# A change to a kernel

A Trainium2 kernel in Tile. Each change is traced through the code before it is run; then its result is given, and at the end why.

## The inputs

From the reference program:

~~~python
D_MODEL = 1024
BATCH = 1
SEQ = 512
DEPTH = 2
DEC_BATCH = 1
DEC_SEQ = 64
PAST_LEN = 512
CHUNK = 64
Q_BLOCK = 128
N_AB_LAYERS = (DEPTH + 1) // 2
N_SB_LAYERS = DEPTH // 2
N_SUB = 3
DN_HEADS = 8
DN_DK = 64
DN_DV = 64
DN_WIDTH = DN_HEADS * DN_DK
DN_CONV = 4
SC_WIDTH = D_MODEL // 2
SC_CONV = 3
AB_PROJ = 3 * DN_WIDTH + DN_HEADS * DN_DV + 2 * DN_HEADS + 3 * SC_WIDTH
AB_OUT = DN_HEADS * DN_DV + SC_WIDTH
SB_HEADS = 16
SB_DH = D_MODEL // SB_HEADS
SB_WIDTH = SB_HEADS * SB_DH
D_FF = 2816
NORM_EPS = 1e-6
kernel_name = 'hybrid_gdn_shortconv_stickbreak_stream_step'
~~~

The reference program's inputs, by name, type and shape:

~~~text
x_prompt: float32 [1, 512, 1024]
x_sample: float32 [1, 64, 1024]
c_prompt: float32 [1, 1024]
c_sample: float32 [1, 1024]
state_delta: float32 [1, 1, 8, 64, 64]
state_qkv_conv: float32 [1, 1, 3, 1536]
state_sconv: float32 [1, 1, 2, 512]
cache_k: float32 [1, 1, 16, 512, 64]
cache_v: float32 [1, 1, 16, 512, 64]
norm_g: float32 [2, 3, 1024]
ada_w: float32 [2, 1024, 9216]
ada_b: float32 [2, 9216]
ff_w_in: float32 [2, 2, 1024, 5632]
ff_w_out: float32 [2, 2, 2816, 1024]
ab_w_in: float32 [1, 1024, 3600]
ab_conv_qkv: float32 [1, 4, 1536]
dn_A_log: float32 [1, 8]
dn_dt_bias: float32 [1, 8]
dn_norm_g: float32 [1, 64]
sc_conv: float32 [1, 3, 512]
ab_w_out: float32 [1, 1024, 1024]
sb_w_qkv: float32 [1, 1024, 3072]
sb_w_out: float32 [1, 1024, 1024]
final_g: float32 [1024]
~~~

## The kernel

This version passes the check below. Parts that the changes do not touch are left out, as marked.

~~~python
from contextlib import ExitStack
import concourse.bass as bass
import concourse.tile as tile
from concourse import mybir
from concourse._compat import with_exitstack
import concourse._compat as _compat
def _warn_once_fixed(msg, *args, **kwargs):
    kwargs.pop("level", None)
    pass
_compat.warn_once_per_call_stack = _warn_once_fixed
_compat.log.warn_once_per_call_stack = _warn_once_fixed
try:
# ... lines 13 to 21 left out
OP = mybir.AluOpType
AX = mybir.AxisListType
P = 128
NT = 576
# ... lines 26 to 28 left out
D = 1024
FF = 2816
CHUNKS = ((0, 8), (8, 8), (16, 6))
EPS = 1e-6
LOV = (2, 5)
AHEAD = 3
LAG = 2
# ... lines 36 to 41 stand in the diff
        n = max(1, len(tiles) // 2)
        out.append([tiles[:n], tiles[n:]] if len(tiles) > 1 else [tiles])
    def ffn(f):
        for j0, nj in CHUNKS:
# ... lines 46 to 48 left out
            for ms in outs(nj):
# ... lines 50 to 70 left out
    for ks in SBO:
        for ms in outs(len(ks)):
# ... lines 73 to 75 left out
MIX0 = [("ab", "k0"), ("q0", "v0"), ("k1", "q1"), ("v1", "z0"), ("C0", "x0"), ("k2", "q2"), ("v2", "z1"), ("B0", "z2"),
        ("C1", "x1"), ("k3", "q3"), ("v3", "z3"), ("C2", "x2"), ("B1", "B2"), ("C3", "x3"), ("B3",)]
# ... lines 78 to 81 left out
def blocks(gr):
    return sum(len(t[2]) for t in gr)
def outs(nk):
    n = 2 if nk > 4 else (4 if nk > 2 else 8)
    return [tuple(range(m, m + n)) for m in range(0, 8, n)]
class Model:
# ... lines 88 to 135 stand in the diff
    def __getattr__(self, op):
        real = getattr(self.eng, op)
        def call(*args, **kw):
# ... lines 139 to 146 stand in the diff
    def cost(self, op, out, ins):
        n = Model.size(out)
        ps = any(str(x.space) == bass.MemoryType.PSUM for x in ins + [out])
# ... lines 150 to 175 stand in the diff
    def tile(self, shape, dt, name, bufs=None):
        kw = {"bufs": bufs} if bufs else {}
# ... lines 178 to 186 stand in the diff
    def clock(self):
        return self.m.t["PE"]
    def spawn(self, gen, at=0.0):
        t = [at, gen, False]
        self.tasks.append(t)
        return t
    def _step(self, t):
        self.running = True
        try:
            t[0] = next(t[1])
        except StopIteration:
            t[2] = True
            self.tasks.remove(t)
        self.running = False
    def tick(self):
        if self.running:
# ... lines 203 to 209 stand in the diff
        self.until(lambda: t[2])
# ... lines 211 to 224 stand in the diff
        for g, gr in enumerate(pr):
            grans.append((i, g))
            offs[i, g] = off
            off += P * blocks(gr) * P
    base = Ring(M, ctx.enter_context(tc.tile_pool(name="base", bufs=1)), 1)
# ... lines 230 to 235 stand in the diff
                                            ("PE", nc.tensor)))
    def dma(out, in_, eng="SP"):
        (nc.sync if eng == "SP" else nc.scalar).dma_start(out, in_)
        outs, ins = ([x] if hasattr(x.tensor, "bufs") else [] for x in (out, in_))
# ... lines 240 to 246 stand in the diff
    cm = base.tile([P, 6, P], F32, name="cm")
    XH = base.tile([P, 8, NT], F32R, name="XH")
    XL = base.tile([P, 8, NT], F32R, name="XL")
    mod = base.tile([P, 2, 9, 8, 2], F32, name="mod")
    ones = base.tile([P, P], F32, name="ones")
    V.memset(ones, 1.0)
    dma(small, a["small"])
    ident, Ule, Lgt, Ulb, Lgb, vis = (cm[:, i, :] for i in range(6))
    sm = {}
    c0 = 0
    for n, sh in SMALL:
# ... lines 258 to 265 left out
        sm[n] = v
# ... lines 267 to 276 left out
            t = wst.tile([P, 1024], F32, name="stage")
# ... lines 278 to 340 left out
        ps = {}
# ... lines 342 to 370 left out
        for c1, c2 in ((0.703952253 * 2.38924456, -0.703952253), (1.5 * (1 + d), -0.5 * (1 + d))):
# ... lines 372 to 388 left out
        ps = psum.tile([P, 288], F32, name="a")
        T.matmul(ps, ones, acc[half], start=True, stop=False)
# ... lines 391 to 422 left out
        for c0, c1, g in GROUPS[half]:
# ... lines 424 to 431 left out
    def ada_tile(pool, cb, l, j, kt):
        w = aw.pop((l, j * 8 + kt))
        for g in range(2):
            jk = pool.tile([P, D], BF, name="jk")
            V.scalar_tensor_tensor(jk, w, 1.0, cb[:, g, :], op0=OP.mult, op1=OP.mult,
                                   accum_out=mod[:, l, j, kt, g:g + 1])
# ... lines 438 to 463 left out
        dma(cb, bass.AP(tensor=a["c"].tensor, offset=a["c"].offset, ap=[[0, P], [D, 2], [1, D]]))
# ... lines 465 to 522 left out
    def mixer0(pool, task, npool):
# ... lines 524 to 527 left out
        LgbR = pool.tile([P, P], F32R, name="LgbR")
# ... lines 529 to 532 left out
        gs = pool.tile([P, 2, 4], F32, name="gs")
        cst = pool.tile([P, 12, 2, 3], F32, name="cst")
        sst = pool.tile([P, 4, 2, 2], F32, name="sst")
        prev = {}
        gdn_tasks = []
        def ab_task(ab):
# ... lines 539 to 578 left out
            A.activation(EG, pg, AF.Exp)
            for i, src in enumerate((beta, EG[:, 0], EG[:, 1])):
                for h in range(2):
                    G.tensor_copy(B9[:, i, :, h:8:2].rearrange("p a n -> p n a"),
                                  src[:, 0:4, h::2])
                    r = slice(h * 64, h * 64 + 64)
                    G.tensor_copy(B9[r, i, :, 8], src[r, 4, h::2])
            for i, src in enumerate((gh, gl)):
                for h in range(2):
                    r = slice(h * 64, h * 64 + 64)
                    G.tensor_copy(gs[r, i], src[r, 4, h::2].bitcast(F32))
            S.spawn(decay_task(0))
        def raw_evac(i, raw, half, ps):
            if half == 0:
                G.memset(raw[:, 0:3], 0.0)
                G.tensor_copy(raw[:, 515:518], sm["sconv_qkv"][:, i])
                A.activation(raw[:, 3:291], ps, AF.Copy)
            else:
                A.activation(raw[:, 291:515], ps[:, 0:224], AF.Copy)
                A.activation(raw[:, 518:582], ps[:, 224:288], AF.Copy)
        def conv(raw, out, w, taps, n):
# ... lines 600 to 606 stand in the diff
                yield S.clock + 300.0
            lock.add(k)
        xs = x.rearrange("p a b -> p (a b)")
        def own(p, name, shape, at):
            if p != 2:
                return pool.tile(shape, F32, name=name, bufs=2)
            n = shape[1] * (shape[2] if len(shape) > 2 else 1)
# ... lines 614 to 621 stand in the diff
                    c = 2 * p + h
                    V.tensor_scalar(rh[:, n], Ule, gh[:, n, c:c + 1].bitcast(F32), None, op0=OP.mult)
                    V.tensor_scalar(rl[:, n], Ule, gl[:, n, c:c + 1].bitcast(F32), None, op0=OP.mult)
                yield M.ready(rh, rl)
                pd = psum.tile([P, 4, P], F32, name="a")
                T.matmul(pd, LgtR, rh, start=True, stop=False)
                T.matmul(pd, LgtR, rl, start=False, stop=True)
                DM[h] = own(p, f"DM{h}", [P, 4, P], 3334 + 512 * h)
                A.activation(DM[h], pd, AF.Exp)
# ... lines 631 to 643 stand in the diff
            nv = own(p, "nv", [P, 4, P], 2822)
            ssq = pool.tile([P, 18], F32, name="ssq")
            sq = t2k(P, 4 * P).rearrange("p (n t) -> p n t", t=P)
            pk = psum.tile([P, 4, P], F32, name="a")
            for n in range(4):
                T.transpose(pk[:, n, :], kq[:, 0, n * P:(n + 1) * P], ident)
            A.activation(ktok, pk, AF.Copy)
            V.tensor_mul(sq, ktok, ktok)
            V.tensor_reduce(ssq[:, 0:8], sq.rearrange("p n (h d) -> p n h d", h=2), axis=AX.X, op=OP.add)
            yield S.clock + 300.0
            pq = psum.tile([P, 4, P], F32, name="a")
            for n in range(4):
                T.transpose(pq[:, n, :], kq[:, 1, n * P:(n + 1) * P], ident)
            sq = t2k(P, 4 * P).rearrange("p (n t) -> p n t", t=P)
            A.activation(sq, pq, AF.Square)
            V.tensor_reduce(ssq[:, 9:17], sq.rearrange("p n (h d) -> p n h d", h=2), axis=AX.X, op=OP.add)
            pt = psum.tile([P, 3, 64], F32, name="a")
            for h, r in enumerate(hs):
# ... lines 662 to 669 stand in the diff
            V.tensor_scalar(ssq, ssq, EPS, None, op0=OP.add)
            rsqrt(ssq, rs, tt)
            nrm = pool.tile([P, 9], F32, name="nrm")
            V.tensor_mul(nrm, ssq[:, 0:9], rs[:, 0:9])
            sc = pool.tile([P, 6, 9], F32, name="sc", bufs=3)
            be, eg, ege = (B9[:, i, p, :] for i in range(3))
            rk, rq = rs[:, 0:9], rs[:, 9:18]
            V.tensor_mul(sc[:, 1], be, rk)
            V.scalar_tensor_tensor(sc[:, 0], sc[:, 1], -1.0, rk, op0=OP.mult, op1=OP.mult)
            V.tensor_mul(sc[:, 2], rk, ege)
            V.tensor_scalar(sc[:, 3], rq, 0.125, None, op0=OP.mult)
            V.tensor_mul(sc[:, 4], sc[:, 3], eg)
            V.tensor_scalar(sc[:, 5], eg, -1.0, None, op0=OP.mult)
            c1, c3, c4, c5, c6, neg = (sc[:, i] for i in range(6))
            yield S.clock + 300.0
            pv = psum.tile([P, 4, P], F32, name="a")
            for n in range(4):
                T.transpose(pv[:, n, :], vt[:, n * P:(n + 1) * P], ident)
            V.tensor_mul(nv.rearrange("p n (h d) -> p (n h) d", h=2), pv.rearrange("p n (h d) -> p (n h) d", h=2),
                         nrm[:, 0:8].unsqueeze(2).to_broadcast([P, 8, 64]))
            V.tensor_scalar(stok[:, 2], stok[:, 2], nrm[:, 8:9], None, op0=OP.mult)
            k3 = ktok.rearrange("p n (h d) -> p (n h) d", h=2)
            G.tensor_mul(k3, k3, c4[:, 0:8].unsqueeze(2).to_broadcast([P, 8, 64]))
            G.tensor_scalar(stok[:, 0], stok[:, 0], c4[:, 8:9], None, op0=OP.mult)
# ... lines 694 to 700 stand in the diff
                    pk = psum.tile([P, 2, 2, P], F32, name="a")
                    for i in range(2):
                        n = n0 + i
                        T.matmul(pk[:, i], kq[hs[h], 0, n * P:(n + 1) * P], kq[hs[h], 0:2, n * P:(n + 1) * P],
                                 start=True, stop=True)
                    for i in range(2):
                        n = n0 + i
                        ci = 2 * n + h
                        V.scalar_tensor_tensor(nat[:, h * 4 + n], pk[:, i, 0], c1[:, ci:ci + 1], DM[h][:, n],
                                               op0=OP.mult, op1=OP.mult)
# ... lines 711 to 819 stand in the diff
            h0, h1 = hs
            yield from take("chunk")
            zst = pool.tile([P, 64], F32, name="zst")
            dma(zst, a["sdelta"][:, p])
            dst = pool.tile([P, 2, 64], F32, name="dst")
            yield M.ready(nat, zst)
            ot = pool.tile([P, 9, 64], F32, name="ot")
            u_s = pool.tile([P, 64], F32, name="us")
            x_s = pool.tile([P, 64], F32, name="xs")
            ps1 = psum.tile([P, 2, 64], F32, name="a")
            for r in hs:
                T.matmul(ps1[r, 0], kq[r, 0, SOFF:CV], zst[r], start=True, stop=True)
                T.matmul(ps1[r, 1], kq[r, 1, SOFF:CV], zst[r], start=True, stop=True)
            V.scalar_tensor_tensor(x_s, ps1[:, 0], neg[:, 8:9], stok[:, 2], op0=OP.mult, op1=OP.add)
            A.activation(ot[:, 8], ps1[:, 1], AF.Copy, scale=c6[:, 8:9])
            Sb = pool.tile([P, P], F32, name="Sb", bufs=2)
            for n in range(4):
                xr = pool.tile([P, 2, 64], F32, name="xr")
                cs = slice(n * P, (n + 1) * P)
                if n:
                    pa = psum.tile([P, 2, 64], F32, name="a")
                    T.matmul(pa, kq[:, 0, cs], Sb, start=True, stop=True)
                    for h in range(2):
                        ci = 2 * n + h
                        V.scalar_tensor_tensor(xr[:, h], pa[:, h], neg[:, ci:ci + 1], nv[:, n, h * 64:h * 64 + 64],
                                               op0=OP.mult, op1=OP.add)
                    pb = psum.tile([P, 2, 64], F32, name="a")
                    T.matmul(pb, kq[:, 1, cs], Sb, start=True, stop=True)
                    for h in range(2):
# ... lines 849 to 854 stand in the diff
                    T.matmul(pu[:, h], nat[:, h * 4 + n], xv[:, h], start=True, stop=True)
                if n == 0:
                    T.matmul(pu[:, 2], nat[:, 8], x_s, start=True, stop=True)
                uu = pool.tile([P, 2, 64], F32, name="uu")
                for h in range(2):
                    ci = 2 * n + h
# ... lines 861 to 867 stand in the diff
                    Sn = pool.tile([P, P], F32, name="Sb", bufs=2)
                    G.memset(Sn[h0, h1], 0.0)
                    G.memset(Sn[h1, h0], 0.0)
                for h, r in enumerate(hs):
                    dst_ap = Sn[r, r] if n < 3 else dst[r, 0]
                    if n:
                        V.scalar_tensor_tensor(dst_ap, Sb[r, r], EG[r, 2, n, 2 * p + h:2 * p + h + 1], pn[r, r],
                                               op0=OP.mult, op1=OP.add)
                    else:
                        V.tensor_copy(dst_ap, pn[r, r])
# ... lines 878 to 883 stand in the diff
                        V.scalar_tensor_tensor(ot[:, ci], po[:, h], c5[:, ci:ci + 1], ot[:, ci], op0=OP.mult, op1=OP.add)
# ... lines 885 to 891 stand in the diff
                        T.matmul(pz[r], stok[r, 0], u_s[r], start=True, stop=True)
                    for h, r in enumerate(hs):
                        V.scalar_tensor_tensor(dst[r, 1], zst[r], EG[r, 2, 4, 2 * p + h:2 * p + h + 1], pz[r],
# ... lines 895 to 897 left out
                yield M.ready(Sb) if n < 3 else S.clock
            dma(o["delta"][:, :, p], dst)
            so = t2k(P, 576).rearrange("p (n t) -> p n t", t=64)
# ... lines 901 to 907 left out
            V.tensor_mul(ot, ot, ro.unsqueeze(2).to_broadcast([P, 9, 64]))
            while p not in zdone:
                yield S.clock + 2000.0
            yield M.ready(ot)
            pt = psum.tile([P, 4, P], F32, name="a")
            for n in range(4):
                T.transpose(pt[:, n, :], ot[:, 2 * n:2 * n + 2], ident)
            V.scalar_tensor_tensor(sy[:, p, 0:NPR], pt.rearrange("p n t -> p (n t)"), sm["dn_g"], sy[:, p, 0:NPR],
                                   op0=OP.mult, op1=OP.mult)
# ... lines 917 to 920 left out
            V.scalar_tensor_tensor(sy[:, p, NPR:NT], pt, sm["dn_g"], sy[:, p, NPR:NT], op0=OP.mult, op1=OP.mult)
        zdone = set()
        raws, conv_in = {}, {}
        def evac_for(names):
            def evac(g, half, ps):
# ... lines 926 to 928 left out
                if nm == "ab":
                    if half == 0:
                        prev["ab"] = pool.tile([P, RAW], F32, name="raw", bufs=4)
                    A.activation(prev["ab"][:64, t0:t1], ps[:64], AF.Copy)
                    if half == 1:
                        prev["abt"] = S.spawn(ab_task(prev["ab"]))
                    return
                i = int(i)
                if c in "kqv":
                    if half == 0:
                        if c == "k":
                            if i == 3:
                                S.until(lambda: len(gdn_tasks) > 0 and gdn_tasks[0][2])
                            if i:
                                S.spawn(decay_task(i))
                            KQ[i] = own(i, "kq", [P, 2, CV], 0)
                        if c == "v":
                            VT[i] = pool.tile([P, RAW], F32, name="raw", bufs=4)[:, :CV]
# ... lines 947 to 949 left out
                    if half == 1:
                        raw = raws.pop(nm)
                        out = {"k": lambda: KQ[i][:, 0], "q": lambda: KQ[i][:, 1], "v": lambda: VT[i]}[c]()
                        G.tensor_copy(cst[:, ti, 0], raw[:, 512:515])
                        G.tensor_copy(cst[:, ti, 1], raw[:, 579:582])
# ... lines 955 to 965 stand in the diff
                        zdone.add(i)
                elif c == "B":
                    if half == 0:
                        bt = pool.tile([P, RAW], F32, name="raw", bufs=4)[:, :NT]
                        conv_in["B", i] = bt
                    A.activation(conv_in["B", i][:, t0:t1], ps, AF.Copy)
                    if half == 1:
                        V.tensor_mul(sy[:, 4 + i], sy[:, 4 + i], conv_in["B", i])
                elif c == "C":
                    if half == 0:
                        conv_in["C"] = pool.tile([P, RAW], F32, name="raw", bufs=4)[:, :NT].rearrange("p (h t) -> p h t", h=2)
                    A.activation(conv_in["C"][:, half], ps, AF.Copy)
                elif c == "x":
                    if half == 0:
                        conv_in["x"] = pool.tile([P, RAW], F32, name="raw", bufs=4)
                        G.memset(conv_in["x"][:, 0:2], 0.0)
                        G.tensor_copy(conv_in["x"][:, 514:516], sm["sconv_sc"][:, i])
# ... lines 983 to 1018 left out
    def mixer1(pool, task, npool):
# ... lines 1020 to 1033 left out
        hs = (slice(0, 64), slice(64, 128))
        def att_pair(p, qf, kf, vf):
# ... lines 1036 to 1113 left out
            def pv(gi):
                po = psum.tile([P, 256], F32, name="a")
# ... lines 1116 to 1182 left out
    with tc.tile_pool(name="ada", bufs=1) as ap, tc.tile_pool(name="ffn", bufs=1) as fp:
# ... lines 1184 to 1208 left out
        cT = ap.tile([P, 8, 2], F32, name="cT")
# ... lines 1210 to 1243 left out
        row = ap.tile([P, D], F32, name="awp", bufs=3)[0:2]
# ... lines 1245 to 1258 left out
        def feed(kt):
# ... lines 1260 to 1265 left out
            if kt == 4:
# ... lines 1267 to 1269 left out
                dma(cm, a["cm"])
        task = feed
        at = S.spawn(ada_task(ap, cb, [(0, j) for j in range(2, 9)], 5600.0))
        task = ffn(0, 0, fp, task, modulated(npool, 0, 1))
        assert at[2]
    with tc.tile_pool(name="m0", bufs=1) as mp:
        mp = Ring(M, mp)
        task = mixer0(mp, task, npool)
    with tc.tile_pool(name="ada", bufs=1) as ap, tc.tile_pool(name="ffn", bufs=1) as fp:
        ap, fp = Ring(M, ap), Ring(M, fp)
        cb = ada_cond(ap)
        at = S.spawn(ada_task(ap, cb, [(1, j) for j in range(9)], 8500.0))
        task = ffn(0, 2, fp, task, modulated(npool, 1, 0))
        task = ffn(1, 0, fp, task, modulated(npool, 1, 1))
        assert at[2]
    with tc.tile_pool(name="m1", bufs=1) as mp:
        mp = Ring(M, mp)
        task = mixer1(mp, task, npool)
    with tc.tile_pool(name="ffn", bufs=1) as fp:
        fp = Ring(M, fp)
        task = ffn(1, 2, fp, task, final)
# ... lines 1291 to 1297 stand in the diff
    from concourse import mybir as _mybir
    from concourse.bass_utils import run_bass_kernel_spmd as _run
    a = {k: _np.asarray(v) for k, v in inputs.items()}
    f32 = _np.float32
    cols = lambda v: v.reshape(-1, P).T
    src = {}
    for f in range(4):
        src["in", f] = a["ff_w_in"][f // 2, f % 2]
        src["out", f] = a["ff_w_out"][f // 2, f % 2]
    src["ab", 0] = a["ab_w_in"][0]
    src["abo", 0] = a["ab_w_out"][0]
    src["sb", 0] = a["sb_w_qkv"][0]
    src["sbo", 0] = a["sb_w_out"][0]
    wab = _np.zeros((D, P), f32)
# ... lines 1312 to 1314 left out
    for pr in plan():
        for gr in pr:
            tiles = []
            for s, f, ks, c in gr:
                w = wab if c == "ab" else src[s, f][:, c:c + P]
                w = w[ks[0] * P:(ks[-1] + 1) * P]
                tiles.append(w.reshape(len(ks), P, P).transpose(1, 0, 2))
            flat.append(_np.concatenate(tiles, axis=1).ravel())
    w = _np.concatenate(flat)
    xall = _np.concatenate([a["x_prompt"][0], a["x_sample"][0]], axis=0)
    xT = xall.T.reshape(8, P, NT).transpose(1, 0, 2)
    ada = a["ada_w"].transpose(0, 2, 1).reshape(2, 72, P, D)
    bc = lambda v: _np.tile(v.reshape(1, -1), (P, 1))
    parts = {
# ... lines 1329 to 1331 left out
        "w_qkv": a["ab_conv_qkv"][0].T.reshape(12, P, 4).transpose(1, 0, 2).reshape(P, -1),
        "w_sc": a["sc_conv"][0].T.reshape(4, P, 3).transpose(1, 0, 2).reshape(P, -1),
        "dn_g": _np.concatenate([a["dn_norm_g"][0], a["dn_norm_g"][0]]).reshape(P, 1),
        "dt_bias": bc(a["dn_dt_bias"][0]),
# ... lines 1336 to 1341 stand in the diff
    small = _np.concatenate([parts[n] for n, _ in SMALL], axis=1)
    i = _np.arange(P)
    r, c = i[:, None], i[None, :]
    same = (r // 64) == (c // 64)
    cm = _np.stack([r == c, r <= c, r > c, (r <= c) & same, (r > c) & same,
                    (c < r % 64) & (c < 64)], axis=1).astype(f32)
    ck = a["cache_k"][0, 0].transpose(0, 2, 1).reshape(8, P, 512)
    cv = a["cache_v"][0, 0].reshape(8, 2, 4, P, 64).transpose(0, 3, 2, 1, 4).reshape(8, P, 4, P)
    arrays = {
        "w": w, "x": xT, "ada": ada, "small": small, "cm": cm, "ck": ck, "cv": cv,
        "c": _np.concatenate([a["c_prompt"], a["c_sample"]], axis=0),
# ... lines 1353 to 1355 left out
    arrays = {k: _np.ascontiguousarray(v) for k, v in arrays.items()}
    outs = {"y": (P, 8, NT), "delta": (P, 2, 4, 64), "qkvconv": (P, 12, 2, 3), "sconv": (P, 4, 2, 2),
            "k": (8, P, NT), "v": (8, P, NT)}
    nc = _bacc.Bacc("TRN2", target_bir_lowering=False, num_devices=1)
    ia = {k: nc.dram_tensor(f"in_{k}", v.shape, _mybir.dt.from_np(v.dtype), kind="ExternalInput").ap()
          for k, v in arrays.items()}
# ... lines 1362 to 1369 left out
    sc = got["sconv"].transpose(2, 3, 1, 0).reshape(2, 2, 512)
    kk = got["k"].reshape(16, 64, NT).transpose(0, 2, 1)
    vv = got["v"].reshape(16, 64, NT).transpose(0, 2, 1)
# ... lines 1373 to 1378 left out
~~~

## The check

Each version is built for the chip and then run in the instruction-level simulator with its race detector on. The run must end, and the outputs must be finite and agree with the reference within bounds. A version can fail by a data race, a semaphore race, a deadlock, NaN or inf, wrong values, a read of memory that it has not written, or a refusal by the build. The simulator fills memory that was never written with NaN and refuses most reads of bytes that still belong to an earlier tile. Tile gives a tile its slot at its first write; tiles of one tag take their slots in the order in which the code first writes them, while other ready work may be reordered; a deadlock over slots is found when the kernel is built. The race detector takes semaphore waits and drains, with what follows from them, as order. Queue order serves between TensorE's matmuls and transposes, except in the row-tile case below; on another engine it does not order a compute instruction's write after an earlier compute instruction's read, whatever the distance. It also counts as data races, when nothing orders them, two engines on one PSUM bank and 32-partition quadrant, reads included; two matmuls from different row tiles of one tiling mode into one bank and quadrant; and two Pool instructions in which different Q7 cores both read or both write the same 16 partitions, the cores being counted from each operand's start partition. A wait on an engine's compute instruction covers its earlier compute instructions. Most reads of SBUF or PSUM bytes last written under another tensor's name are refused, padding included.

## Change 1, to the kernel above

~~~diff
--- before.py
+++ after.py
@@ -36,6 +36,7 @@
 RAW = 582
 CV = 579
 SOFF = 515
+SEM = 200.0
 def plan():
     out = []
     def two(tiles):
@@ -88,48 +89,58 @@
     def __init__(self):
         self.t = {"PE": 0.0, "DVE": 0.0, "ACT": 0.0, "POOL": 0.0, "SP": 0.0, "DMA": 0.0}
         self.w, self.r, self.base, self.ring = {}, {}, {}, {}
+        self.table = None
     @staticmethod
     def region(ap):
         v = ap.ap
         if str(ap.space) == bass.MemoryType.DRAM:
-            return 0, 1 << 40
-        lo = ap.offset % v[0][0]
-        return lo, lo + sum(abs(s) * (n - 1) for s, n in v[1:]) + 1
+            return 0, 1 << 40, 0, 1
+        p, lo = divmod(ap.offset, v[0][0])
+        return lo, lo + sum(abs(s) * (n - 1) for s, n in v[1:]) + 1, p, p + v[0][1]
     @staticmethod
     def size(ap):
         n = 1
         for _, c in ap.ap[1:]:
             n *= c
         return n
-    def _end(self, table, ap):
-        lo, hi = self.region(ap)
-        return max((e for a, b, e in table.get(ap.tensor.name, ()) if a < hi and lo < b), default=0.0)
+    def _end(self, table, ap, eng=None):
+        lo, hi, p, q = self.region(ap)
+        return max((e if eng is None else e + (130.0 if eng == f else SEM) for a, b, c, d, f, e in
+                    table.get(ap.tensor.name, ()) if a < hi and lo < b and c < q and p < d), default=0.0)
     def ready(self, *aps):
         return max(self._end(self.w, ap) for ap in aps)
     def alloc(self, key, bufs, name):
         ring = self.ring.setdefault(key, [])
         if len(ring) >= bufs:
             old = ring.pop(0)
-            ends = [e for t in (self.w, self.r) for _, _, e in t.pop(old, ())]
+            ends = [row[-1] for t in (self.w, self.r) for row in t.pop(old, ())]
             self.base[name] = max(ends, default=0.0)
         ring.append(name)
+    def free(self, key, bufs):
+        ring = self.ring.get(key, [])
+        if len(ring) < bufs:
+            return 0.0
+        return max((row[-1] for t in (self.w, self.r) for row in t.get(ring[0], ())), default=0.0)
     def issue(self, eng, outs, ins, cost):
         start = self.t[eng]
         for ap in ins:
-            start = max(start, self._end(self.w, ap) + 60.0)
+            start = max(start, self._end(self.w, ap, eng))
+            if str(ap.space) == bass.MemoryType.PSUM:
+                ends = [row[-1] + SEM for row in self.r.get(ap.tensor.name, ()) if row[4] != eng]
+                start = max([start] + ends)
         for ap in outs:
             start = max(start, self._end(self.w, ap), self._end(self.r, ap), self.base.get(ap.tensor.name, 0.0))
         end = start + cost
         self.t[eng] = end
-        self.mark(outs, ins, end)
+        self.mark(outs, ins, end, eng)
         return end
-    def mark(self, outs, ins, end):
+    def mark(self, outs, ins, end, eng):
         for table, aps in ((self.w, outs), (self.r, ins)):
             for ap in aps:
-                lo, hi = self.region(ap)
+                lo, hi, p, q = self.region(ap)
                 rows = table.setdefault(ap.tensor.name, [])
-                rows[:] = [x for x in rows if not (lo <= x[0] and x[1] <= hi)]
-                rows.append((lo, hi, end))
+                rows[:] = [x for x in rows if not (lo <= x[0] and x[1] <= hi and p <= x[2] and x[3] <= q)]
+                rows.append((lo, hi, p, q, eng, end))
 class Eng:
     def __init__(self, model, name, eng):
         self.m, self.name, self.eng = model, name, eng
@@ -139,8 +150,11 @@
             r = real(*args, **kw)
             aps = [x for x in args if hasattr(x, "tensor")]
             out = kw.get("out", aps[0])
-            ins = [x for x in aps if x is not out] + [x for k, x in kw.items() if k != "out" and k != "accum_out" and hasattr(x, "tensor")]
+            ins = aps[0 if "out" in kw else 1:] + [x for k, x in kw.items() if k not in ("out", "accum_out") and hasattr(x, "tensor")]
             outs = [out] + ([kw["accum_out"]] if "accum_out" in kw else [])
+            if op == "activation" and args[2] not in (AF.Copy, AF.Identity, AF.Square, self.m.table):
+                self.m.table = args[2]
+                self.m.t["ACT"] += 1283.0
             self.m.issue(self.name, outs, ins, self.cost(op, out, ins))
             return r
         return call
@@ -150,26 +164,23 @@
         if self.name == "PE":
             if op == "transpose":
                 return 107.0
-            f32 = ins[0].dtype == F32
-            m = Model.size(ins[0])
-            k = ins[0].ap[0][1]
-            if f32:
-                lo = 213.0 if m > 64 else (107.0 if max(m, k) > 32 else 30.0)
-                return max(lo, n * 1.667)
+            if ins[0].dtype == F32:
+                return max(27.0, n * 1.667)
             return max(107.0, n * 0.417 + 3.0)
         if self.name == "ACT":
-            return n * 0.833 + 200.0
+            return n * 0.833 + (51.0 if ps else 95.0)
         if self.name == "POOL":
             if op == "tensor_tensor" or op in ("tensor_mul", "tensor_add", "tensor_sub"):
                 return n * 2.1 + 90.0
             return n * 1.0 + 90.0
+        f = 130.0 if any(Model.size(x) == 1 for x in ins) and n > 1 else 65.0
         if op == "tensor_reduce":
             n = Model.size(ins[0])
         if op == "reciprocal":
             return n * 6.25 + 65.0
         if op in ("tensor_scalar", "tensor_copy", "memset") and not ps:
-            return n * 0.52 + 65.0
-        return n * 1.04 + 65.0
+            return n * 0.52 + f
+        return n * 1.04 + f
 class Ring:
     def __init__(self, model, pool, bufs=1):
         self.m, self.pool, self.bufs = model, pool, bufs
@@ -178,9 +189,11 @@
         t = self.pool.tile(shape, dt, name=name, **kw)
         self.m.alloc((id(self), name), bufs or self.bufs, t.tensor.name)
         return t
+    def free(self, name, bufs=None):
+        return self.m.free((id(self), name), bufs or self.bufs)
 class Sched:
-    def __init__(self, model):
-        self.m = model
+    def __init__(self, model, room):
+        self.m, self.room = model, room
         self.tasks = []
         self.running = False
     @property
@@ -203,7 +216,7 @@
             return
         while True:
             due = [t for t in self.tasks if t[0] <= self.clock]
-            if not due:
+            if not due or self.room() > self.clock:
                 return
             self._step(due[0])
     def finish(self, t):
@@ -211,14 +224,12 @@
     def until(self, done):
         while not done():
             u = min(self.tasks, key=lambda v: v[0])
-            if u[0] > self.clock:
-                self.m.t["PE"] = u[0]
+            self.m.t["PE"] = max(self.clock, u[0], self.room())
             self._step(u)
 @with_exitstack
 def encoder_step(ctx: ExitStack, tc: tile.TileContext, a, o):
     nc = tc.nc
     M = Model()
-    S = Sched(M)
     pairs = plan()
     grans, offs, off = [], {}, 0
     for i, pr in enumerate(pairs):
@@ -230,6 +241,7 @@
     wst = Ring(M, ctx.enter_context(tc.tile_pool(name="wst", bufs=3)), 3)
     wsp = Ring(M, ctx.enter_context(tc.tile_pool(name="wsp", bufs=2)), 2)
     psum = Ring(M, ctx.enter_context(tc.tile_pool(name="psum", bufs=4, space=bass.MemoryType.PSUM)), 4)
+    S = Sched(M, lambda: psum.free("a"))
     dram = Ring(M, ctx.enter_context(tc.tile_pool(name="dram", bufs=2, space=bass.MemoryType.DRAM)), 2)
     ctx.enter_context(tc.manual_schedule())
     V, A, G, T = (Eng(M, n, e) for n, e in (("DVE", nc.vector), ("ACT", nc.scalar), ("POOL", nc.gpsimd),
@@ -240,7 +252,7 @@
         ap = (outs or ins)[0]
         start = M.issue(eng, outs, ins, 60.0)
         M.t["DMA"] = max(M.t["DMA"], start + 1300.0) + 4.0 * ap.ap[0][1] * Model.size(ap) / 300.0
-        M.mark(outs, ins, M.t["DMA"] + 700.0)
+        M.mark(outs, ins, M.t["DMA"] + 700.0, eng)
     NSM = a["small"].shape[1]
     x = base.tile([P, 8, NT], F32, name="x")
     small = base.tile([P, NSM], F32, name="small")
@@ -600,7 +612,7 @@
             V.tensor_scalar(out, raw[:, 0:n], w[:, 0:1], None, op0=OP.mult)
             for j in range(1, taps):
                 V.scalar_tensor_tensor(out, raw[:, j:j + n], w[:, j:j + 1], out, op0=OP.mult, op1=OP.add)
-        KQ, VT, ST, decay = {}, {}, {}, {}
+        KQ, VT, decay = {}, {}, {}
         lock = set()
         def take(k):
             while k in lock:
@@ -614,8 +626,25 @@
             v = xs[:, at:at + n]
             return v.rearrange("p (a b) -> p a b", b=shape[2]) if len(shape) > 2 else v
         def decay_task(p):
+            while not prev["abt"][2]:
+                yield S.clock + 300.0
             DM = {}
+            rs2 = pool.tile([P, 2, 64], F32R, name="rs2")
+            for h, r in enumerate((slice(0, 64), slice(64, 128))):
+                for i in range(2):
+                    V.tensor_scalar(rs2[r, i], Ulb[r, r], gs[r, i, p:p + 1], None, op0=OP.mult)
+            yield M.ready(rs2)
+            pd = psum.tile([P, 64], F32, name="a")
+            T.matmul(pd, LgbR, rs2[:, 0], start=True, stop=False)
+            T.matmul(pd, LgbR, rs2[:, 1], start=False, stop=True)
+            PS = pool.tile([P, P], F32, name="PS", bufs=3)
+            G.memset(PS, 0.0)
+            for r in (slice(0, 64), slice(64, 128)):
+                A.activation(PS[r, r], pd[r], AF.Exp)
+                G.affine_select(PS[r, r], PS[r, r], pattern=[[1, 64]], base=0, channel_multiplier=-1,
+                                compare_op=OP.is_ge, fill=0.0)
             for h in range(2):
+                yield max(pool.free("t2k", 3), S.clock)
                 rh = t2k(P, 4 * P, F32R).rearrange("p (n t) -> p n t", t=P)
                 rl = t2k(P, 4 * P, F32R).rearrange("p (n t) -> p n t", t=P)
                 for n in range(4):
@@ -631,13 +660,15 @@
                 G.affine_select(DM[h], DM[h], pattern=[[0, 4], [1, P]], base=0, channel_multiplier=-1,
                                 compare_op=OP.is_ge, fill=0.0)
                 yield S.clock + 500.0
-            decay[p] = DM
+            decay[p] = DM, PS
         def t2k(parts, n, dt=F32):
             return pool.tile([P, NT], dt, name="t2k", bufs=3)[:parts, :n]
         def gdn_pair(p, kq, vt):
             h0, h1 = slice(0, 64), slice(64, 128)
             hs = (h0, h1)
             yield from take("prep")
+            while not prev["abt"][2]:
+                yield S.clock + 300.0
             yield M.ready(kq, vt)
             ktok = own(p, "ktok", [P, 4, P], 2310)
             stok = pool.tile([P, 3, 64], F32, name="stok", bufs=3)
@@ -662,8 +693,8 @@
                 for i, src in enumerate((kq[r, 0, SOFF:CV], kq[r, 1, SOFF:CV], vt[r, SOFF:CV])):
                     T.matmul(pt[r, i, :], src, ident[r, r], start=True, stop=True)
             V.tensor_copy(stok, pt)
-            sq2 = pool.tile([P, 2, 64], F32, name="sqs")
-            G.tensor_mul(sq2, stok[:, 0:2], stok[:, 0:2])
+            sq2 = t2k(P, 128).rearrange("p (n t) -> p n t", t=64)
+            V.tensor_mul(sq2, stok[:, 0:2], stok[:, 0:2])
             V.tensor_reduce(ssq[:, 8:18:9], sq2, axis=AX.X, op=OP.add)
             rs = pool.tile([P, 18], F32, name="rs", bufs=3)
             tt = pool.tile([P, 18], F32, name="tt")
@@ -694,7 +725,7 @@
             nat = own(p, "nat", [P, 9, P], 1158)
             while p not in decay:
                 yield S.clock + 500.0
-            DM = decay[p]
+            DM, PS = decay[p]
             for h in range(2):
                 yield M.ready(DM[h])
                 for n0 in (0, 2):
@@ -711,109 +742,104 @@
                         V.scalar_tensor_tensor(DM[h][:, n], pk[:, i, 1], rk[:, ci:ci + 1], DM[h][:, n],
                                                op0=OP.mult, op1=OP.mult)
                     yield S.clock + 300.0
-            rs2 = pool.tile([P, 2, 64], F32R, name="rs2")
-            for h, r in enumerate(hs):
-                for i in range(2):
-                    G.tensor_scalar(rs2[r, i], Ulb[r, r], gs[r, i, p:p + 1], None, op0=OP.mult)
-            PS = pool.tile([P, P], F32, name="PS", bufs=3)
-            G.memset(PS, 0.0)
             G.memset(nat[:, 8], 0.0)
-            yield M.ready(rs2)
-            pd = psum.tile([P, 64], F32, name="a")
-            T.matmul(pd, LgbR, rs2[:, 0], start=True, stop=False)
-            T.matmul(pd, LgbR, rs2[:, 1], start=False, stop=True)
             pk = psum.tile([P, 2, 64], F32, name="a")
             for h, r in enumerate(hs):
                 T.matmul(pk[r], kq[r, 0, SOFF:CV], kq[r, 0:2, SOFF:CV], start=True, stop=True)
-            ds = pool.tile([P, 64], F32, name="ds")
-            A.activation(ds, pd, AF.Exp)
+            yield M.ready(PS)
             for h, r in enumerate(hs):
-                G.affine_select(ds[r], ds[r], pattern=[[1, 64]], base=0, channel_multiplier=-1,
-                                compare_op=OP.is_ge, fill=0.0)
-            for h, r in enumerate(hs):
-                V.scalar_tensor_tensor(nat[r, 8, r], pk[r, 0], c1[r, 8:9], ds[r], op0=OP.mult, op1=OP.mult)
-                V.scalar_tensor_tensor(PS[r, r], pk[r, 1], rk[r, 8:9], ds[r], op0=OP.mult, op1=OP.mult)
+                V.scalar_tensor_tensor(nat[r, 8, r], pk[r, 0], c1[r, 8:9], PS[r, r], op0=OP.mult, op1=OP.mult)
+                V.scalar_tensor_tensor(PS[r, r], pk[r, 1], rk[r, 8:9], PS[r, r], op0=OP.mult, op1=OP.mult)
             lock.remove("prep")
-            ST[p] = (ktok, stok, nv, sc, nat, DM, PS)
-        def solve(gp):
-            for p in (2 * gp, 2 * gp + 1):
-                while p not in ST:
-                    yield S.clock + 500.0
-            nats = [ST[2 * gp][4], ST[2 * gp + 1][4]]
-            yield M.ready(*nats)
+            yield M.ready(nat)
+            yield from inverse(nat)
+            yield from gdn_chunks(p, ktok, stok, nv, sc, nat, DM, PS)
+        r4 = [slice(32 * i, 32 * i + 32) for i in range(4)]
+        def each(f):
+            for u in range(9):
+                for r in r4:
+                    f(u, r)
+        def spill(src, dst):
+            d = dram.tile([9, P, 32], F32, name="dz")
+            rows, blk = d.rearrange("u p t -> p u t"), d.rearrange("u (b s) t -> (u b) s t", s=32)
+            dma(rows if src.shape[0] == P else blk, src)
+            dma(dst, rows if dst.shape[0] == P else blk)
+        def inverse(nat):
             yield from take("solve")
-            d1 = dram.tile([2, 9, 4, 32, 32], F32, name="d1")
-            for i in range(2):
-                for b in range(4):
-                    r = slice(b * 32, b * 32 + 32)
-                    dma(d1[i, :, b].rearrange("u s t -> s u t"), nats[i][r, :, r])
-            z = pool.tile([P, 9 * P], F32, name="sol", bufs=2)[:72, :1024].rearrange("p (s t) -> p s t", t=32)
-            tb = pool.tile([P, 9 * P], F32, name="sol", bufs=2)[:72, :1024].rearrange("p (s t) -> p s t", t=32)
+            big = lambda n: pool.tile([P, 1024], F32, name="iz", bufs=2)[:n]
+            z, tb = (big(36).rearrange("p (s t) -> p s t", t=32) for _ in range(2))
             G.memset(tb, 0.0)
             G.memset(bass.AP(tensor=tb.tensor, offset=tb.offset, ap=[tb.ap[0], [33, 32]]), 1.0)
-            yield M.ready(d1)
-            dma(z.rearrange("p s t -> p (s t)"), d1.rearrange("i u b s t -> (i u b) (s t)"))
+            cd = t2k(P, 288).rearrange("p (u t) -> p u t", t=32)
+            for b, r in enumerate(r4):
+                (V.tensor_copy(cd[r], nat[r, :, r]) if b % 2 else A.activation(cd[r], nat[r, :, r], AF.Copy))
+            spill(cd, z)
             yield M.ready(z)
-            for j in range(31):
-                tm = pool.tile([72, 256], F32, name="tm")
-                n, m = 31 - j, j + 1
-                v3 = tm[:, :n * m].rearrange("p (a b) -> p a b", b=m)
-                V.tensor_mul(v3, z[:, j, j + 1:].unsqueeze(2).to_broadcast([72, n, m]),
-                             tb[:, j, :m].unsqueeze(1).to_broadcast([72, n, m]))
-                V.tensor_add(tb[:, j + 1:, :m], tb[:, j + 1:, :m], v3)
-                if j in (5, 11, 17, 23):
+            at = lambda t, off, *dims: bass.AP(tensor=t.tensor, offset=t.offset + off, ap=[t.ap[0], [528, 2], *dims])
+            for j in range(15):
+                n, m = 15 - j, j + 1
+                v = bass.AP(tensor=z.tensor, offset=z.offset + 16, ap=[z.ap[0], [496, 2], [32, n], [1, m]])
+                V.tensor_mul(v, at(z, j * 33 + 1, [1, n], [0, m]), at(tb, j * 32, [0, n], [1, m]))
+                tr = at(tb, j * 32 + 32, [32, n], [1, m])
+                V.tensor_add(tr, tr, v)
+                if j == 7:
                     yield M.t["DVE"] - 1500.0
+            yield M.ready(tb)
             A.activation(z, tb.rearrange("p t s -> p s t"), AF.Copy)
+            F, Ft = (pool.tile([P, 9, 32], F32, name=n) for n in ("iF", "iT"))
+            spill(tb, Ft)
             yield M.ready(z)
-            d2 = dram.tile([2, 2, 36, 32, 32], F32, name="d2")
-            dma(d2[0].rearrange("i u x y -> (i u) x y"), tb)
-            dma(d2[1].rearrange("i u x y -> (i u) x y"), z)
-            yield M.ready(d2)
-            Tus = []
+            spill(z, F)
+            yield M.ready(F, Ft)
+            vv = t2k(P, 288).rearrange("p (n t) -> p n t", t=32)
+            G.memset(vv[:, :, 16:32], 0.0)
+            po = psum.tile([P, 9, 16], F32, name="a")
+            each(lambda u, r: T.matmul(po[r, u], nat[r, u, r], Ft[r, u, 0:16], start=True, stop=True))
+            V.tensor_scalar(vv[:, :, 0:16], po, sm["low"], None, op0=OP.mult)
+            yield M.ready(vv)
+            gt, g = (psum.tile([P, 9, 16], F32, name="a") for _ in range(2))
+            each(lambda u, r: T.matmul(gt[r, u], F[r, u], vv[r, u, 0:16], start=True, stop=True))
+            each(lambda u, r: T.matmul(g[r, u], vv[r, u], F[r, u, 16:32], start=True, stop=True))
+            V.tensor_add(Ft[:, :, 0:16], Ft[:, :, 0:16], gt)
+            V.tensor_add(F[:, :, 16:32], F[:, :, 16:32], g)
+            Tu = big(64)[:, :512].rearrange("p (u t) -> p u t", t=64)
+            G.memset(Tu[r4[0], :, 32:64], 0.0)
+            yield M.ready(F, Ft)
+            for i, r in enumerate(r4):
+                (V.tensor_copy(nat[r, :, r], F[r]) if i % 2 else A.activation(nat[r, :, r], F[r], AF.Copy))
             for i in range(2):
-                Tu = pool.tile([P, 9 * P], F32, name="sol", bufs=2).rearrange("p (u t) -> p u t", t=P)
-                Tus.append(Tu)
-                G.memset(Tu, 0.0)
-                for b in range(4):
-                    r = slice(b * 32, b * 32 + 32)
-                    for k, U in enumerate((Tu, nats[i])):
-                        dma(U[r, :, r], d2[k, i].rearrange("(u b) x y -> x u b y", b=4)[:, :, b, :])
+                V.tensor_copy(Tu[r4[i], :, r4[i]], Ft[r4[i], 0:8])
             h0, h1 = slice(0, 64), slice(64, 128)
-            q4 = [slice(32 * i, 32 * i + 32) for i in range(4)]
-            for i in range(2):
-                Tu, nat = Tus[i], nats[i]
-                yield M.ready(Tu, nat)
-                pa = psum.tile([P, 9, 32], F32, name="a")
-                vv = t2k(P, 288).rearrange("p (n t) -> p n t", t=32)
-                for e in (0, 2):
-                    for u in range(9):
-                        T.matmul(pa[q4[e + 1], u], nat[q4[e], u, q4[e + 1]], Tu[q4[e], u, q4[e]], start=True, stop=True)
-                A.activation(vv[q4[1]], pa[q4[1]], AF.Copy)
-                V.tensor_copy(vv[q4[3]], pa[q4[3]])
-                yield M.ready(vv)
-                pa = psum.tile([P, 9, 32], F32, name="a")
-                for e in (0, 2):
-                    for u in range(9):
-                        T.matmul(pa[q4[e], u], vv[q4[e + 1], u], nat[q4[e + 1], u, q4[e + 1]], start=True, stop=True)
-                        T.matmul(pa[q4[e + 1], u], nat[q4[e + 1], u, q4[e + 1]], vv[q4[e + 1], u], start=True, stop=True)
-                for e in (0, 2):
-                    A.activation(nat[q4[e], :, q4[e + 1]], pa[q4[e]], AF.Copy)
-                    V.tensor_copy(Tu[q4[e + 1], :, q4[e]], pa[q4[e + 1]])
-                yield M.ready(Tu, nat)
-                pa = psum.tile([P, 8, 64], F32, name="a")
-                v6 = t2k(P, 512).rearrange("p (n t) -> p n t", t=64)
-                for u in range(8):
-                    T.matmul(pa[h1, u], nat[h0, u, h1], Tu[h0, u, h0], start=True, stop=True)
-                A.activation(v6[h1], pa[h1], AF.Copy)
-                yield M.ready(v6)
-                pa = psum.tile([P, 8, 64], F32, name="a")
-                for u in range(8):
-                    T.matmul(pa[h0, u], v6[h1, u], nat[h1, u, h1], start=True, stop=True)
-                V.tensor_copy(nat[h0, 0:8, h1], pa[h0])
-                gdn_tasks.append(S.spawn(gdn_chunks(2 * gp + i)))
+            pa = psum.tile([P, 9, 32], F32, name="a")
+            vv = t2k(P, 288).rearrange("p (n t) -> p n t", t=32)
+            for e in (0, 2):
+                for u in range(9):
+                    T.matmul(pa[r4[e + 1], u], nat[r4[e], u, r4[e + 1]], Ft[r4[e], u], start=True, stop=True)
+            A.activation(vv[r4[1]], pa[r4[1]], AF.Copy)
+            V.tensor_copy(vv[r4[3]], pa[r4[3]])
+            yield M.ready(vv)
+            pa = psum.tile([P, 9, 32], F32, name="a")
+            for e in (0, 2):
+                for u in range(9):
+                    T.matmul(pa[r4[e], u], vv[r4[e + 1], u], F[r4[e + 1], u], start=True, stop=True)
+            for u in range(9):
+                T.matmul(pa[r4[1], u], F[r4[1], u], vv[r4[1], u], start=True, stop=True)
+            V.tensor_copy(Tu[r4[1], :, r4[0]], pa[r4[1], 0:8])
+            for e in (0, 2):
+                A.activation(nat[r4[e], :, r4[e + 1]], pa[r4[e]], AF.Copy)
+            yield M.ready(Tu, nat)
+            pa = psum.tile([P, 8, 64], F32, name="a")
+            v6 = t2k(P, 512).rearrange("p (n t) -> p n t", t=64)
+            for u in range(8):
+                T.matmul(pa[h1, u], nat[h0, u, h1], Tu[h0, u], start=True, stop=True)
+            A.activation(v6[h1], pa[h1], AF.Copy)
+            yield M.ready(v6)
+            pa = psum.tile([P, 8, 64], F32, name="a")
+            for u in range(8):
+                T.matmul(pa[h0, u], v6[h1, u], nat[h1, u, h1], start=True, stop=True)
+            V.tensor_copy(nat[h0, 0:8, h1], pa[h0])
             lock.remove("solve")
-        def gdn_chunks(p):
-            ktok, stok, nv, sc, nat, DM, PS = ST[p]
+        def gdn_chunks(p, ktok, stok, nv, sc, nat, DM, PS):
             c1, c3, c4, c5, c6, neg = (sc[:, i] for i in range(6))
             kq = KQ[p]
             hs = (slice(0, 64), slice(64, 128))
@@ -849,6 +875,8 @@
                         ci = 2 * n + h
                         A.activation(ot[:, ci], pb[:, h], AF.Copy, scale=c6[:, ci:ci + 1])
                     yield M.ready(xr)
+                else:
+                    yield M.ready(x_s)
                 xv = xr if n else nv[:, 0].rearrange("p (h d) -> p h d", h=2)
                 pu = psum.tile([P, 3, 64], F32, name="a")
                 for h in range(2):
@@ -861,7 +889,7 @@
                     V.tensor_scalar(uu[:, h], pu[:, h], c3[:, ci:ci + 1], None, op0=OP.mult)
                 if n == 0:
                     V.tensor_scalar(u_s, pu[:, 2], c3[:, 8:9], None, op0=OP.mult)
-                yield M.ready(uu)
+                yield M.ready(uu, u_s)
                 pn = psum.tile([P, P], F32, name="a")
                 T.matmul(pn, ktok[:, n], uu, start=True, stop=True)
                 if n < 3:
@@ -878,6 +906,8 @@
                 po = psum.tile([P, 3, 64], F32, name="a")
                 for h in range(2):
                     T.matmul(po[:, h], DM[h][:, n], uu[:, h], start=True, stop=True)
+                if n == 0:
+                    T.matmul(po[:, 2], PS, u_s, start=True, stop=True)
                 for h in range(2):
                     ci = 2 * n + h
                     if n:
@@ -885,7 +915,6 @@
                     else:
                         V.tensor_scalar(ot[:, ci], po[:, h], c5[:, ci:ci + 1], None, op0=OP.mult)
                 if n == 0:
-                    T.matmul(po[:, 2], PS, u_s, start=True, stop=True)
                     V.scalar_tensor_tensor(ot[:, 8], po[:, 2], c5[:, 8:9], ot[:, 8], op0=OP.mult, op1=OP.add)
                     pz = psum.tile([P, 64], F32, name="a")
                     for r in hs:
@@ -955,11 +984,7 @@
                         conv(raw, out, sm["w_qkv"][:, ti], 4, CV)
                         A.activation(out, out, AF.Silu)
                         if c == "v":
-                            if i == 0:
-                                S.finish(prev["abt"])
-                            S.spawn(gdn_pair(i, KQ[i], VT[i]))
-                            if i % 2:
-                                S.spawn(solve(i // 2))
+                            gdn_tasks.append(S.spawn(gdn_pair(i, KQ[i], VT[i])))
                 elif c == "z":
                     A.activation(sy[:, i, t0:t1], ps, AF.Silu)
                     if half == 1:
@@ -1291,7 +1316,7 @@
         S.finish(task[0])
         S.finish(task[1])
 SMALL = [("ada_b", (2, 72)), ("norm_g", (6, 8)), ("final_g", (8,)), ("w_qkv", (12, 4)), ("w_sc", (4, 3)),
-         ("dn_g", (1,)), ("dt_bias", (8,)), ("A_log", (8,)), ("sconv_qkv", (12, 3)), ("sconv_sc", (4, 2)), ("cT", (8, 2)), ("e2", (2,))]
+         ("dn_g", (1,)), ("dt_bias", (8,)), ("A_log", (8,)), ("sconv_qkv", (12, 3)), ("sconv_sc", (4, 2)), ("cT", (8, 2)), ("e2", (2,)), ("low", (1,))]
 def kernel(**inputs):
     import numpy as _np
     import concourse.bacc as _bacc
@@ -1336,6 +1361,7 @@
         "A_log": bc(a["dn_A_log"][0]),
         "sconv_qkv": a["state_qkv_conv"][0, 0].T.reshape(12, P, 3).transpose(1, 0, 2).reshape(P, -1),
         "cT": _np.stack([a["c_prompt"][0], a["c_sample"][0]], axis=1).reshape(8, P, 2).transpose(1, 0, 2).reshape(P, 16),
+        "low": (_np.arange(P)[:, None] % 32 >= 16).astype(f32),
         "e2": _np.eye(P, 2, dtype=f32),
         "sconv_sc": a["state_sconv"][0, 0].T.reshape(4, P, 2).transpose(1, 0, 2).reshape(P, -1),
     }
~~~

### Trace

1. Hunks, in order.
- `SEM`, `Model`, `cost`, `Ring.free`, `Sched(room)`, `M.mark`: host timing model only; they shift the trace order of tasks.
- `ST` dropped; `decay_task` gains `rs2`, a PSUM `pd` [P,64], `PS` (bufs=3) and waits on `prev["abt"]`.
- `gdn_pair`: same wait; `sq2` moves to tag `t2k` and to VectorE; `ds` is replaced by `PS`; it chains `inverse` and `gdn_chunks`.
- `solve` replaced by `inverse`: tags `iz` (bufs=2), `iF`, `iT`, DRAM `dz`, PSUM tiles `po`, `gt`, `g`, `pa`.
- `gdn_chunks`: `po[:, 2]` matmul moved ahead of the VectorE reads; one extra yield.
- Spawn site simplified; `low` added to `small`.

2. `decay_task`. `gs` is written in `ab_task`, and the loop on `prev["abt"][2]` puts that write first in trace order. `decay_task(0)` is spawned at the end of `ab_task`, so it runs after the flag is set. `G.memset(PS, 0.0)` covers all 128 columns, then Exp fills `PS[0:64,0:64]` and `PS[64:128,64:128]`. In `gdn_pair`, `nat[r, 8, r]` reads `PS[r, r]` before the in-place update on the next line. The values equal the old `ds[r]`. The off-diagonal zeros needed by `T.matmul(po[:, 2], PS, u_s)` come from the memset.

3. Are Pool core overlaps created? `memset(PS)` writes partitions 64..79 with core 4. `affine_select(PS[64:128])` writes them with core 0, counted from its start partition. Between them, `A.activation(PS[r, r])` overwrites memset bytes and is read by the select, so memset → ACT → select are chained by semaphores. The two selects touch disjoint partitions.

4. `spill` shapes. `cd` is [128,9,32], so `src.shape[0] == P` selects `rows`. `z` is [36,32,32] and reads `blk`: (u b) = 9×4 = 36 blocks, and row s of block b is partition 32b+s. `spill(tb, Ft)` writes `blk` and reads `rows`, giving `Ft[32b+t, u, s] = tb[t, s]`. `F` takes the transpose through `z`. All 9×128×32 elements of `d` are written before the read.

5. Substitution loop. `at` steps 528 = 16×32+16, the second 16×16 diagonal block.
- j=0: n=15, m=1; the `z` read is at offset 1..15 (row 0) and 529..543. Scratch `v` starts at 16 with row step 32, and at 16+496 = 512 (row 16, column 0).
- j=7: n=8, m=8; the read is row 7, columns 8..15; scratch is rows 0..7, columns 16..23.
- j=14: n=1, m=15; the read is element 463 and 991; `tr` is rows 15 and 31.
Scratch lies in the off-diagonal quarters of `z` and the reads in the diagonal quarters, so they are disjoint. The largest index is 480+528+14 = 1022 < 1024. The upper-right coupling in `z` is overwritten, but it is re-read from `nat`, and `z` is rewritten whole from `tb`.

6. The 16-merge, values. With N = `nat[r,u,r]`, `po` = Nᵀ·`Ft[:,0:16]`. Rows 16..31 give N₁₂ᵀ·T₁, and `low` zeroes rows 0..15. `gt` = Fᵀ·vv adds T₂N₁₂ᵀT₁ into `Ft` rows 16..31. `g` = vvᵀ·`F[:,16:32]` is its transpose, with rows 16..31 zero through `G.memset(vv[:, :, 16:32], 0.0)`. Any lower-left content of `nat` meets only masked rows or zero rows of `Ft`, so the algebra is right.

7. The 16-merge, PSUM. `po` is 9×16×4 = 576 bytes, one bank. In `each`, operands start at partition 32i and the output starts at 32i: tiles (0,0), (32,32), (64,64), (96,96). These are four row tiles in one bank, but each writes its own quadrant. The check counts a race only for one bank and one quadrant, so `po`, `gt` and `g` each close. `gt` and `g` are separate live tiles in separate banks. The Trainium skill, page "TensorE: Matmul & The Clock Gate", allows positions 0/32/64/96; the old first `pa` already mapped 0→32 and 64→96, and (96,96) is within the stated set.

8. Start partitions of two SBUF inputs. `V.tensor_scalar(vv, po, sm["low"])` has one PSUM input and a pointer at partition 0. `V.tensor_add(Ft, Ft, gt)` has one PSUM input. `nat[r,8,r]` combines `c1[r]` and `PS[r,r]` with the same start. `V.tensor_mul(v, ...)` reads `z` and `tb`, both at partition 0.

9. First 32-merge `pa` (1152 bytes): row tile 0 writes quadrant 1, row tile 2 writes quadrant 3. ACT then reads quadrant 1 and DVE quadrant 3, different quadrants. `vv` is written only on `r4[1]` and `r4[3]`, and only those are read.

10. Second `pa`. For e=0 row tile 1 writes quadrant 0; for e=2 row tile 3 writes quadrant 2. The added loop has `F[r4[1]]`, row tile 1, writing quadrant 1. No quadrant takes two row tiles. DVE reads quadrant 1 and ACT quadrants 0 and 2. Quadrant 3 is never written and is not read: the readers are `pa[r4[1], 0:8]` and `pa[r4[e]]`.

11. Is all of `Tu` written? It is [64,8,64]. The memset covers [0:32, :, 32:64], the copies from `Ft` cover [0:32,:,0:32] and [32:64,:,32:64], and the `pa` copy covers [32:64,:,0:32]. `Tu[h0, u]` is therefore complete. The dropped lower half was never an operand of the 64-merge, which read `Tu[h0, u, h0]`.

12. Slots.
- `iz`: `z` takes slot 0, `tb` slot 1, and `Tu` needs a release. `z` is last read by `spill(z, F)` and `tb` by `spill(tb, Ft)` and the transposing copy, all traced before the `Tu` memset. The next `inverse` starts only after `lock.remove("solve")`.
- `dz`: the first spill's read fed `z`, and the third spill is traced after it.
- PSUM `a` (4 slots): no yield lies between any new tile's allocation and its last read. `yield M.ready(PS)` is the exception; it holds `pk` once, under the `prep` lock.
- `t2k` (3 slots): across yields `decay_task` holds 2 and `inverse` holds 1. A fourth allocation, such as `sq`, could need the oldest tile while its reader is not yet traced. The held readers are matmuls, the new writers are on VectorE or ScalarE, and a cycle needs a particular interleaving. That interleaving depends on modelled clocks and cannot be settled by hand.

13. Cross-task waits. `k3` waits for `gdn_tasks[0][2]`, now the whole of pair 0, which needs `zdone` 0; `z0` comes in the same group as `v1`, well before `k3`. That frees the bufs=2 `kq`, `DM`, `nat` slots of pair 0 (pair 2 lives in `xs`) and the first `PS` slot for p=3. The release of the `chunk` lock lies in lines left out.

14. The moved `po[:, 2]` matmul has its own `start=True` group on its own columns, after closed groups. All three matmuls use K=128, and the VectorE reads now follow them. SBUF shrinks: `sol` (2×4608) and `tm` go, while `iz` (2×4096) and `iF`, `iT` (1152 each) arrive; the net is +64 bytes before `sqs` and `ds` are removed, so slightly negative.

15. Weighing. No certain fault was found in values, coverage or banks. The riskiest new access is the four row tiles of `each` sharing the bank of `po`, closed by the output slice `po[r, u]`, which gives each row tile its own quadrant. A slot deadlock on `t2k` or `a` under the new task order stays possible. The forecast is a pass.

Verdict before the run: it passes the check (chance of passing: 66 in 100).

### Result

The version deadlocked.

~~~text
DeadlockException: Deadlock detected!
Tile rs2_5307 (needed by I-5308, InstTensorScalarPtr from kernel.py::150) is waiting for a slot of tag 'rs2' (without tag= or offset=, a tile's tag is its name) of pool 'm0' (bufs=1); all of that tag's slots are held by rs2_5302.
Tile stage_5501 (needed by I-5502, InstDMACopy from kernel.py::250) is waiting for a slot of tag 'stage' (without tag= or offset=, a tile's tag is its name) of pool 'wst' (bufs=3); all of that tag's slots are held by stage_5209, stage_5272, stage_5380.
Tile d_5537 (needed by I-5538, InstMatmult from kernel.py::150) is waiting for a slot of tag 'd' (without tag= or offset=, a tile's tag is its name) of pool 'psum' (bufs=4); all of that tag's slots are held by d_5342, d_5382, d_5473, d_5503.
If the tiles on a line above must be live at the same time, raise bufs= for their tag or give some of them another tag.
  line 1389, in kernel: with tile.TileContext(nc) as tc:
~~~

## Trying a fix

The message's first line has rs2_5307 waiting at I-5308 for rs2_5302, the one slot of tag rs2 in m0. The four tensor_scalar writes of one `decay_task` fit the numbers 5303 to 5306; then the added `yield M.ready(rs2)` suspends it before its matmuls. Another `decay_task`, likewise released by `prev["abt"]`, then writes its rs2. VectorE waits there for matmuls traced later, which the TensorE queue likely reaches only after I-5538, the wait for a slot of tag d. The stage and d lines are likely its consequences. The repair tried here traces write and read together. Deleting the yield does so without SBUF; more buffers would only count tasks. `yield M.ready(rh, rl)` is the same slip: two suspended decay tasks need four t2k slots of three, so it goes too.

~~~diff
--- before.py
+++ after.py
@@ -634,5 +634,4 @@
                 for i in range(2):
                     V.tensor_scalar(rs2[r, i], Ulb[r, r], gs[r, i, p:p + 1], None, op0=OP.mult)
-            yield M.ready(rs2)
             pd = psum.tile([P, 64], F32, name="a")
             T.matmul(pd, LgbR, rs2[:, 0], start=True, stop=False)
@@ -652,5 +651,4 @@
                     V.tensor_scalar(rh[:, n], Ule, gh[:, n, c:c + 1].bitcast(F32), None, op0=OP.mult)
                     V.tensor_scalar(rl[:, n], Ule, gl[:, n, c:c + 1].bitcast(F32), None, op0=OP.mult)
-                yield M.ready(rh, rl)
                 pd = psum.tile([P, 4, P], F32, name="a")
                 T.matmul(pd, LgtR, rh, start=True, stop=False)
~~~

Each `rs2`, `rh` and `rl` now has its matmuls traced before any other task can allocate its tag, so no decay task holds such a slot across a yield. Values, banks and bytes stay the same. `inverse` still holds one t2k tile across a yield, which leaves two for rh and rl. The task order shifts, and the first deadlock may have hidden a fault in raw, chunk or inverse tiles. A pass is somewhat more likely than not. Chance of passing: 60 in 100.

The patched version passed the check.

The run confirms that the deadlock is gone; the patched version was not run on a chip. The patch cures the fault without a lock. It gives up the pauses in which other tasks could be traced between VectorE's writes and the matmuls. The `rh, rl` pause stood in the passing kernel and its removal was not tested alone, so it is not proven necessary. The roles of tags `d` and `stage` rest on left-out lines.

## Why change 1 failed

The rule comes from the check's statement, the message and the kernel's `tc.manual_schedule()`: a tile takes its slot at its first write and waits there while all of its tag's slots are held, so with each engine's order fixed a reader traced later, behind work that needs that write or waits for something queued behind it, closes a cycle. Before the change, `rs2` was allocated in `gdn_pair` between `take("prep")` and `lock.remove("prep")`, one pair at a time. `decay_task` holds no lock.

On a chip. The build stops while the instructions are being ordered, so no program exists and nothing reaches a chip.

The trace in hindsight. Step 2 visited `decay_task` but checked only `gs` order and `PS` coverage. Step 12 listed `iz`, `dz`, `a` and `t2k` and never `rs2`, although step 1 had named it. The trace assumed one `decay_task` at a time: "across yields `decay_task` holds 2".

The printed code showed otherwise. `rs2` has no `bufs=` in a bufs=1 pool, and `S.spawn(decay_task(i))` waits for no earlier `decay_task` at i = 1 and 2. Whether two tasks meet depends on modelled clocks, but the missing lock was visible.

Step 14's sum is wrong: 8192 + 2×1152 = 10496 bytes arrive, and 9216 (`sol`) + 1024 (`tm`) = 10240 go, so the net is +256, not +64. Removing `sqs` (512) and `ds` (256) gives −512. The `t2k` and `a` tags that step 15 doubted are not in the message, and their allocations stand unchanged in the patched version, though it no longer holds `rh` and `rl` across a yield. Step 12 has two harmless slips: `G.memset(tb, 0.0)` writes `tb` before the DMA writes `z`, so `tb` takes its slot first, and the first `vv` of tag `t2k` is first written on GpSimd by `G.memset(vv[:, :, 16:32], 0.0)`, not on VectorE or ScalarE.

To carry over. When a tile allocation moves out of a locked region into a task that can be spawned several times, check each tag held across a `yield`: where a write that waits for the slot could hold up the holder's reader, the tiles of that tag that can be held or wanted at once must not outnumber `bufs` (one task may hold several), or a lock must span from allocation to last read, or no `yield` may stand between the two.
